# A change to a kernel

A Trainium2 kernel in raw Bass. Each change is traced through the code before it is run; then its result is given, and at the end why.

## The inputs

From the reference program:

~~~python
D_MODEL = 1024
BATCH = 1
SEQ = 512
DEPTH = 2
HEAD_DIM = 64
ROPE_THETA = 10000.0
EPS = 1e-6
NEG_INF = -1e30
Q_BLOCK = 128
MLA_HEADS = 8
MLA_Q_RANK = 256
MLA_KV_RANK = 128
MLA_NOPE_DIM = 64
MLA_ROPE_DIM = 32
MLA_V_DIM = 64
DIL_PATTERNS = ((128, 1), (512, 4), (2048, 16))
DIL_HEADS_PER_GROUP = 4
DIL_HEADS = DIL_HEADS_PER_GROUP * len(DIL_PATTERNS)
BAND_BLOCK = 128
NA_HEADS = 8
NA_KH = 8
NA_KW = 16
GRID_W = 64
N_BRANCH = 3
D_FF = -(-(8 * D_MODEL) // (3 * 256)) * 256
A_COLS = MLA_Q_RANK + MLA_KV_RANK + MLA_ROPE_DIM
B_COLS = 3 * DIL_HEADS * HEAD_DIM
C_COLS = 3 * NA_HEADS * HEAD_DIM
G_COLS = N_BRANCH * D_MODEL
IN_COLS = A_COLS + B_COLS + C_COLS + G_COLS
IN_SPLITS = (MLA_Q_RANK, MLA_Q_RANK + MLA_KV_RANK, A_COLS, A_COLS + B_COLS, A_COLS + B_COLS + C_COLS)
A_OUT = MLA_HEADS * MLA_V_DIM
B_OUT = DIL_HEADS_PER_GROUP * HEAD_DIM
C_OUT = NA_HEADS * HEAD_DIM
N_MIXERS = 2
N_RET = (DEPTH + 1) // 2
N_LRU = DEPTH // 2
RET_HEADS = D_MODEL // 256
def setup_inputs(seed=0):
    out = dict(first_inputs(seed))
    for name, value in second_inputs(seed + 1).items():
        if name != "x":
            out[name + "_2"] = value
    return out
def setup_inputs(seed=0):
    import zlib
    import numpy as np
    out = dict(_drawn_inputs(seed))
    spreads = {}
    factors = {'g_mix': 7.623, 'g_q': 8.0, 'g_kv': 8.0, 'lru_gate_b_2': 23.541, 'g_ffn': 3.283}
    for name, (base, spread) in spreads.items():
        noise = np.random.default_rng([zlib.crc32(name.encode()), seed]).standard_normal(out[name].shape)
        drawn = base * np.exp(spread * noise) if base else spread * noise
        out[name] = __import__('jax').numpy.asarray(drawn.astype(out[name].dtype))
    for name, factor in factors.items():
        out[name] = (out[name] * factor).astype(out[name].dtype)
    return out
~~~

## The kernel

This version passes the check below. Parts that the changes do not touch are left out, as marked.

~~~python
import numpy as np
from contextlib import ExitStack
import concourse.bass as bass
from concourse import mybir
P = 128
S = 512
D = 1024
DEPTH = 2
EPS = 1e-6
NEG = -1e30
KD = D // P
NT = S // P
# ... lines 13 to 31 left out
BANKS = 8
# ... lines 33 to 38 left out
BAND_AT = {"B0": 0, "B0 ends": 2 * P, 1: 3 * P, 2: 4 * P}
# ... lines 40 to 49 left out
TAIL = 3
# ... lines 51 to 84 left out
POST_NORMS = [("post", 0), ("post2", 0), ("post", 1), ("post2", 1)]
def ending(name, layer):
    if name == "post2":
        return [(("f2", layer), "down", 1, m) for m in range(KD)], HALF_F
    return ([("lo", 1, m) for m in range(KD)], 6) if layer else ([("ro", 1, m) for m in range(KD)], 2 * NT)
# ... lines 90 to 93 left out
def early():
    keys, _ = ending("post", 0)
    return [(key, k, None) for key in keys[:NT] for k in range(NT)]
TURN_AT = 3 * NT
def boundary(name, layer):
    keys, n = ending(name, layer)
    first, done = opening(name, layer), 0
    if (name, layer) == ("post", 0):
        done = NT
        for key in keys[NT:]:
            for k in range(done):
                yield key, k, None
    for key in keys:
        for k in range(done, n - TAIL):
            yield key, k, None
    for half in range(2):
        for m, key in enumerate(keys):
            for k in range(n - TAIL, n):
                yield key, k, half
            if half and m in (1, 3):
                yield ("sum" if m == 1 else "spread", name, layer, 0), None, 0
    for half in range(2):
        for k in range(KD):
            for key in first:
                yield key, k, half
            if first and half == 0 and k in (3, 5):
                yield ("sum" if k == 3 else "spread", name, layer, 1), None, 1
    if not first:
        yield ("sum", name, layer, 1), None, 1
        yield ("spread", name, layer, 1), None, 1
def first_uses(steps):
    return [(key, k) for key, k, half in steps if k is not None and half != 1]
# ... lines 126 to 139 left out
def attention_pieces(l):
# ... lines 141 to 158 left out
        at, width = (B_AT, DIL_HEADS * HEAD) if br == "B" else (C_AT, NA_HEADS * HEAD)
# ... lines 160 to 166 left out
    for kind, m, b in gate_steps():
# ... lines 168 to 170 left out
        elif kind == "pr":
            many(out, (l, "pr", m, b), (name, l), range(kt), cols(m * P, P))
    for (_, _, m), k in abreast_order([(l, "wo", m) for m in range(KD)], KD):
        out.append(((l, "wo", m, k), ("w_o", l), k, cols(m * P, P)))
    return out
def ffn_pieces(tag, gate, up, up_at, down, idx):
# ... lines 177 to 184 left out
    def downs(half):
        for m in range(KD):
            many(out, (tag, "down", half, m), (down, idx), range(HALF_F * half, HALF_F * (half + 1)), cols(m * P, P))
# ... lines 188 to 193 left out
def step_piece(key, k):
# ... lines 195 to 198 left out
    if key[0] in ("lu", "ly"):
        return "lru_w_in_2", 0, k, cols((LRU_W if key[0] == "lu" else 0) + key[1] * P, P)
    if key[1] == "down":
        return "ffn_w_out_2", key[0][1], HALF_F + k, cols(key[3] * P, P)
    return "ffn_w_in_2", key[0][1], k, cols((D_FF if key[1] == "up1" else 0) + key[2] * P, P)
def all_pieces():
# ... lines 205 to 210 left out
        for part, at in (("rq", 0), ("rk", RET_HEADS * RET_DK)):
# ... lines 212 to 215 left out
        for part, at in (("rv", 2048), ("rg", 4096)):
# ... lines 217 to 222 left out
    def steps(some):
        for key, k in first_uses(some):
            name, idx, row, c = step_piece(key, k)
            out.append((key + (k,), (name, idx), row, c))
    steps(early())
    steps(boundary("post", 0))
# ... lines 229 to 236 left out
    steps(boundary("post2", 0))
# ... lines 238 to 250 left out
    steps(boundary("post", 1))
    out += ffn_pieces(("f2", 1), "ffn_w_in_2", "ffn_w_in_2", D_FF, "ffn_w_out_2", 1)
    steps(boundary("post2", 1))
    return out
def token_major_key(key):
    return key[0] in ("rv", "rg") or (len(key) > 1 and key[1] == "v")
def pack_plan():
    at, unit, col = {}, 0, 0
    pieces = all_pieces()
    tails = {ending(*norm)[0][0] + (ending(*norm)[1] - TAIL,) for norm in POST_NORMS}
    for key, _, _, c in pieces:
# ... lines 262 to 264 left out
        at[key] = (unit, col, w)
# ... lines 266 to 294 left out
def cell_pair(br, g, j):
    n = n_cells(br, g)
    first = 2 * (j // n)
    return [(2 * j + side, first + side, j % n) for side in range(2)]
# ... lines 299 to 356 left out
class Plan:
    def __init__(self):
        self.index = {}
# ... lines 360 to 362 left out
        self.banks = []
        self.before = []
        self.last = {}
        self.turn = 0
        self.shared = BANKS
    def take(self):
        bank = self.turn % self.shared
        self.turn = bank + 1
        return bank
    def add(self, key, owner, bank=None):
        if bank is None:
            bank = self.take()
        j = len(self.owner)
        self.index[key] = j
        self.count[owner] = self.count.get(owner, 0) + 1
        self.owner.append(owner)
        self.ordinal.append(self.count[owner])
        self.banks.append(bank)
        self.before.append(self.last.get(bank))
        self.last[bank] = j
def make_plan():
    p = Plan()
    def ffn(tag):
        name = "ffn" if tag[0] == "f1" else "pre2"
        first = 0 if tag[0] == "f1" else 1
        begun = opening("post", tag[1]) if first else []
        for half in range(2):
            for f in range(HALF_F * half, HALF_F * (half + 1)):
                if (tag, "up0", f) not in begun:
                    p.add((tag, "up0", f), "act")
                if f == first + 1:
                    p.add(("spread", name, tag[1]), "norm")
                if (tag, "up1", f) not in begun:
                    p.add((tag, "up1", f), "dve")
                if f == first:
                    p.add(("sum", name, tag[1]), "norm")
            for m in range(0 if first and half else KD):
                p.add((tag, "down", half, m), "act" if first else "dve")
# ... lines 401 to 406 stand in the diff
                p.add(key, "norm" if key[0] == "sum" else "scaled", bank)
                if key[0] == "spread" and half == 0:
                    own = {x: p.take() for x in first}
            elif key in first:
# ... lines 411 to 419 stand in the diff
        p.add(("sum", "mix", l), "norm")
        def turned(group):
            for f in range(2):
                p.add((l, "yt") + group + (f,), "dve")
        def latent_chain(m):
            if m == 0:
                p.add(("spread", "mix", l), "norm")
            if m == 2:
                p.add(("sum", "kv", l), "norm")
                p.add(("sum", "q", l), "norm")
                p.add((l, "krot"), "dve")
            if m == 3:
                p.add(("spread", "kv", l), "dve")
                p.add(("spread", "q", l), "dve")
        def attend(br, g, part):
            for kind, j in attention_steps(br, g, part):
                if kind == "V":
                    for t in [j] if turns_v(br, g) else v_tiles(j):
                        p.add((l, "vt" if turns_v(br, g) else "v", br, g, t), "dve" if br == "C" else "act")
                    continue
# ... lines 440 to 446 left out
                for u, i, t in cell_pair(br, g, j):
                    if kind == "S":
                        p.add((l, br, g, "S", u), "act" if br == "A" else "dve")
                    elif kind == "T":
                        p.add((l, br, g, "T", u), t_owner(u))
                    elif ends_head(br, g, j):
                        p.add((l, br, g, "O", i), "dve", SHARED + i % 2)
        for j, (br, g) in enumerate(GROUPS):
            for m in range(n_dense(br, g)):
# ... lines 456 to 461 left out
                elif m < 4:
                    p.add((l, "qk", br, g, m), "act" if br == "B" else "dve")
                elif turns_v(br, g):
# ... lines 465 to 469 left out
                elif m < LAG_O:
# ... lines 471 to 475 left out
        for kind, m, b in gate_steps():
            if kind == "tail":
                attend(*GROUPS[-1], m)
            elif kind == "end":
# ... lines 480 to 485 left out
    for layer in range(2):
        if layer == 0:
            def ret_qk(h):
                for part in ("rq", "rk"):
                    for d in range(2):
                        p.add((part, h, d), "dve")
                        if h == 0 and part == "rq":
                            for name in ("final", "pre"):
                                p.add(("spread" if d else "sum", name, 0), "norm")
# ... lines 495 to 513 left out
        else:
            p.add(("lu", 2), "dve")
            p.add(("sum", "pre", 1), "norm")
            p.add(("lu", 3), "dve")
            p.add(("spread", "pre", 1), "norm")
# ... lines 519 to 535 left out
        cross("post2", layer)
# ... lines 537 to 571 left out
    for i, (key, in_sbuf) in enumerate(out):
# ... lines 573 to 577 left out
def tables():
# ... lines 579 to 585 left out
    def rotation(first, half, n):
        r = np.zeros((P, P), f)
        for base in first:
# ... lines 589 to 607 left out
    half = RET_DK // 2
# ... lines 609 to 623 left out
def build(nc, x_t, weights, vec_dram, fixed_dram, block1_dram, bands_dram, ret_dram, rpb_dram, o_nat, s_nat, out_t):
    plan = make_plan()
    pieces, piece_at, n_units = pack_plan()
    hi_at, lo_at = split_order()
    with ExitStack() as ctx:
        def sb(name, width, dt=F32):
            return ctx.enter_context(nc.sbuf_tensor(name, [P, width], dt))
        def sem(name):
            return ctx.enter_context(nc.semaphore(name))
# ... lines 633 to 650 left out
        banks = [ctx.enter_context(nc.psum_tensor(f"bank{i}", [P, S], F32)) for i in range(BANKS)]
# ... lines 652 to 667 left out
        act_freed = sem("act_freed")
        dve_freed = sem("dve_freed")
# ... lines 670 to 673 left out
        freed_by = {"latent": latent_freed, "act": act_freed, "dve": dve_freed, "norm": norm_freed, "gelu": gelu_freed,
# ... lines 675 to 738 left out
        def bank(key):
            return banks[plan.banks[plan.index[key]]]
        def wait_acc(eng, key):
            eng.wait_ge(acc_ready, plan.index[key] + 1)
        def freed_count(j):
            return plan.ordinal[j] * (KD if plan.owner[j] == "scaled" else 1)
        def wait_freed(eng, key):
            j = plan.index[key]
            eng.wait_ge(freed_by[plan.owner[j]], freed_count(j))
# ... lines 748 to 762 left out
        RAW = 0
# ... lines 764 to 775 left out
        raw = [tile(RAW + m) for m in range(KD)]
# ... lines 777 to 786 left out
        for layer in range(2):
            norms += [(n, layer, 8) for n in ("pre", "post", "pre2", "post2")]
        sq_at, scaled_at, n_sq, n_sc, n_inv = {}, {}, 0, 0, 0
        summed_at, inverse_at = {}, {}
        for name, l, w in norms:
            if (name, l) in POST_NORMS:
# ... lines 793 to 804 left out
            for k in range(w):
# ... lines 806 to 811 left out
                elif name in ("kv", "q"):
                    n_sc += 1
                    scaled_at[name, l, k] = n_sc
        def nth_scaled(name, l, half, k):
            return 2 * KD * POST_NORMS.index((name, l)) + KD * half + k + 1
        def added_late(name, l, k):
            return (name, l) == POST_NORMS[-1] and k % 2
        def wait_x(eng, name, l, half, k):
            if (name, l) != POST_NORMS[-1]:
                eng.wait_ge(x_ready, nth_scaled(name, l, half, k))
            elif k % 2:
# ... lines 823 to 895 left out
        for layer in range(2):
            row_order += [("ly", i) for i in range(NL)] if layer else []
            row_order += [(("f2", layer), "up0", f) for f in range(NF)]
        nth_row = {key: i + 1 for i, key in enumerate(row_order)}
        def stats(br, g, i, t):
            if (br, g) == ("B", 0):
                return stat[:, 8 * t + i:8 * t + i + 1], stat[:, 8 * t + 4 + i:8 * t + 5 + i]
            cu = 16 * g + t * GH + i if br == "B" else i * NT + t
            if br == "A":
                return latent_max[:, cu:cu + 1], latent_sum[:, cu:cu + 1]
            return neg_max[:, cu:cu + 1], row_sum[:, cu:cu + 1]
        def split_ahead(before, l, br, g, j):
            n = n_pairs(br, g)
            if {"A": 5 - g, "B": n - 2 if n > 2 else 1, "C": 6}[br] <= j < n:
                before((l, br, g, "S", 2 * j), 1)
        def weight_pieces(key):
            base = key[:-1] if token_major_key(key) else key
            out = []
            while base + (len(out),) in piece_at:
                out.append(base + (len(out),))
# ... lines 916 to 923 stand in the diff
        start_pos, done_pos, piece_pos, unit_end, pos = {}, {}, {}, {}, 0
        def uses(steps):
            at = pos
            for key, k, half in steps:
                at += 1
                start_pos.setdefault(key, at)
# ... lines 930 to 938 stand in the diff
                if key[0] == "ro":
                    pos = uses(early()[TURN_AT:])
                pos = uses(crossing[key])
            if key in crossed or key in bundle_of and key not in side_by_side:
                continue
            if key == ("ryt", RET_HEADS - 1, 0):
                pos = uses(early()[:TURN_AT])
            keys = side_by_side.get(key, [key])
            if not weighty(key):
                start_pos[key] = done_pos[key] = pos = pos + 1
                continue
            per = [weight_pieces(x) for x in keys]
            assert all(per), key
            for x in keys:
                start_pos[x] = pos + 1
            own = dict(zip(keys, per))
            for x, k in abreast_order(keys, len(per[0])):
                pos += 1
                piece_pos[x, k] = done_pos[x] = pos
                unit_end[piece_at[own[x][k]][0]] = (pos, x, k, None, k == len(own[x]) - 1)
        unit_free, mid = [], 0
        for u in range(n_units):
            p, key, k, half, last = unit_end[u]
            mid += not last
            unit_free.append((p, acc_ready, plan.index[key] + 1) if last else (p, w_used, mid))
        ends_unit = {(key, k, half) for _, key, k, half, last in unit_end.values() if not last}
        def wait_unit_free(eng, u):
            eng.wait_ge(*unit_free[u][1:])
        def units_of(key):
            return piece_at[weight_pieces(key)[-1]][0] + 1
# ... lines 969 to 976 left out
        def _(sp):
# ... lines 978 to 989 left out
            for half in range(2):
                for k in range(KD):
                    wait_x(sp, "post2", 1, half, k)
# ... lines 993 to 995 left out
        def _(pool):
            steps = [0]
            def then(ins):
                steps[0] += 1
                ins.then_inc(pool_order, 1)
                pool.wait_ge(pool_order, steps[0])
# ... lines 1002 to 1009 left out
            def add_to_x(name, l, half, k):
# ... lines 1011 to 1013 left out
                nc.gpsimd.tensor_tensor(half_of(X[k], half), half_of(X[k], half), half_of(raw[k], half), ALU.add) \
                    .then_inc(x_ready, 1)
            def post_norm(name, l):
                for half in range(2):
                    first = half_of(tile(SQ2), half)
                    for k in range(1, POST_SUMMED):
# ... lines 1020 to 1022 left out
                        ins = nc.gpsimd.tensor_tensor(first, first, half_of(tile(SQ2 + k), half), ALU.add)
# ... lines 1024 to 1169 left out
            for layer in range(2):
# ... lines 1171 to 1181 left out
                post_norm("post2", layer)
        @block.scalar
        def _(act):
            steps = [0]
            split = [0]
            def then(ins):
                steps[0] += 1
                ins.then_inc(act_order, 1)
                act.wait_ge(act_order, steps[0])
            def before(key, most=n_units, limit=None):
                limit = done_pos[key] if limit is None else limit
# ... lines 1193 to 1202 left out
            def upto(key, k, half):
                before(key, limit=piece_pos[key, k, half] + 1)
# ... lines 1205 to 1234 left out
            def hi(key, dst, src, gain=None):
                halves[0] += 1
                assert hi_at[key] == halves[0], key
                if gain is None:
# ... lines 1239 to 1262 left out
            def spread_out(name, l, dst, for_queries=None):
# ... lines 1264 to 1266 left out
                if for_queries is not None:
# ... lines 1268 to 1271 left out
            def post_norm(name, l, following=None, gain=None):
                keys, n = ending(name, l)
                first = opening(name, l)
                def square_half(half, m):
                    wait_freed(act, keys[m] if half else keys[m] + ("a",))
                    square(half_of(raw[m], half), half_of(tile(SQ2 + m), half), D ** -0.5)
# ... lines 1278 to 1294 left out
                upto(keys[KD - 1], n - 1 - TAIL, None)
# ... lines 1296 to 1307 left out
                upto(keys[2], n - 1, 1)
# ... lines 1309 to 1311 left out
                upto(keys[5], n - 1, 1)
# ... lines 1313 to 1317 left out
                upto(keys[KD - 1], n - 1, 1)
# ... lines 1319 to 1323 left out
                for k in range(KD):
                    following_hi(1, k)
                    if k == 5:
                        upto(first[-1], 2, 1)
                upto(first[-1], 5, 1)
# ... lines 1329 to 1345 left out
            def attend(l, br, g, part):
                for kind, j in attention_steps(br, g, part):
# ... lines 1348 to 1377 left out
                    elif kind == "S" and br != "C":
                        split_ahead(before, l, br, g, j)
                    for u, i, t in cell_pair(br, g, j):
# ... lines 1381 to 1398 left out
                        elif kind == "T" and t_owner(u) == "act":
# ... lines 1400 to 1405 left out
            def ffn(tag, silu, hid):
# ... lines 1407 to 1410 left out
                for half in range(2):
# ... lines 1412 to 1418 left out
                    if tag[0] == "f2" and half == 0:
                        for m in range(KD):
                            copy_out((tag, "down", 0, m), raw[m])
# ... lines 1422 to 1437 left out
            for l in range(DEPTH):
                cin = [(l, "cin", m) for m in CIN]
                if l:
                    split_x("mix", l, SQ1, after_x(lambda k: (("f1", l - 1), "down", 1, k)),
# ... lines 1442 to 1457 left out
                for j, (br, g) in enumerate(GROUPS):
                    for m in range(n_dense(br, g)):
# ... lines 1460 to 1464 left out
                        elif br == "B" and m < 4:
                            rope_out(l, g, m)
                        elif turns_v(br, g):
# ... lines 1468 to 1479 left out
                for kind, m, b in gate_steps():
                    if kind == "tail":
                        attend(l, *GROUPS[-1], m)
                    elif kind == "end":
                        latent_end(l, "C", "H", 1, 1)
                    elif kind == "gate":
# ... lines 1486 to 1502 left out
            last_x = after_x(lambda k: (("f1", DEPTH - 1), "down", 1, k))
# ... lines 1504 to 1520 left out
            for layer in range(2):
                if layer == 0:
                    for h in range(RET_HEADS):
# ... lines 1524 to 1532 left out
                        if h == 1:
                            for m in range(KD):
                                copy_out(("ro", 0, m), raw[m])
                else:
# ... lines 1537 to 1553 left out
                    for n in range(LRU_BLOCKS):
# ... lines 1555 to 1595 left out
                        for m in lru_out_first(n):
                            copy_out(("lo", 0, m), raw[m])
                    for k in range(2):
                        upto(("lo", 1, KD - 1), k, None)
# ... lines 1600 to 1604 left out
                if layer == 0:
                    post_norm("post2", 0, ("pre", 1), lambda k: v("norm_g", 32 + k))
                else:
                    post_norm("post2", 1)
        @block.vector
        def _(dve):
            steps = [0]
# ... lines 1612 to 1614 left out
            def then(ins):
                steps[0] += 1
                ins.then_inc(dve_order, 1)
                dve.wait_ge(dve_order, steps[0])
            def before(key, most=n_units, limit=None):
                limit = done_pos[key] if limit is None else limit
# ... lines 1621 to 1632 left out
            def lo(key, dst, src, hi_part):
# ... lines 1634 to 1639 left out
                else:
                    ins.then_inc(dve_freed, 1)
            def during(keys, k):
                before(keys[-1], limit=piece_pos[keys[-1], k] + 1)
            def upto(key, k, half):
                before(key, limit=piece_pos[key, k, half] + 1)
            def spread_used(name, l):
                nc.vector.tensor_copy(small[:, 483:484], bank(("spread", name, l))[:, 0:1]).then_inc(dve_freed, 1)
# ... lines 1648 to 1656 left out
                rows_done[0] += 1
                assert nth_row[key] == rows_done[0], key
                nc.vector.tensor_tensor(b[:, :], b[:, :], rb[:, :], ALU.mult).then_inc(row_scaled, 1)
            def rb_ready(name, l):
                before(("spread", name, l))
                wait_freed(dve, ("spread", name, l))
            def scale_latent(name, l, src, gain):
                b = group(("spread", name, l))
                for k in range(len(src)):
                    nc.vector.scalar_tensor_tensor(out=src[k], in0=src[k], scalar=v(*gain(k)), in1=b[:, :],
                                                   op0=ALU.mult, op1=ALU.mult).then_inc(scaled, 1)
                dve.wait_ge(scaled, scaled_at[name, l, len(src) - 1])
                spread_used(name, l)
            def latent_lo(name, l, src, act_tile):
                for k in range(len(src)):
                    lo(("h", name, l, k), part(act_lo, act_tile + k), src[k], part(act_hi, act_tile + k))
            def post_norm(name, l, gain, following=None, next_gain=None):
                keys, n = ending(name, l)
                first = opening(name, l)
                def evict(half, m):
# ... lines 1677 to 1683 stand in the diff
                    key = ("sum", name, l, half)
                    before(key)
                    wait_freed(dve, key)
                    two = slice(2 * half, 2 * half + 2)
                    nc.vector.reciprocal(rstd[:, two], std[:, two]).then_inc(inverse_ready, 1)
                def scale(half, k):
                    own = half_of(raw[k], half)
                    nc.vector.scalar_tensor_tensor(out=own, in0=own, scalar=v(*gain(k)),
                                                   in1=half_of(bank(("spread", name, l, half)), half),
                                                   op0=ALU.mult, op1=ALU.mult).then_inc(raw_scaled, 1)
                    if added_late(name, l, k):
                        dve.wait_ge(raw_scaled, nth_scaled(name, l, half, k))
                        nc.vector.tensor_tensor(half_of(X[k], half), half_of(X[k], half), own, ALU.add) \
                            .then_inc(x_late, 1)
                def following_lo(half, k):
                    key = ("h",) + following + (k, half)
                    dve.wait_ge(hi_ready, hi_at[key])
                    halves[0] += 1
                    assert lo_at[key] == halves[0], key
# ... lines 1703 to 1714 stand in the diff
                evict(1, 1)
                inverse_root(0)
                evict(1, 2)
                evict(1, 3)
                wait_acc(dve, ("spread", name, l, 0))
                if not following:
                    for j in range(2 * KD):
                        if j == KD - 1:
                            inverse_root(1)
                        if j == KD:
                            wait_acc(dve, ("spread", name, l, 1))
                        scale(j // KD, j % KD)
                        if j < NT:
                            evict(1, NT + j)
                    return
                scale(0, 0)
                upto(keys[2], n - 1, 1)
                evict(1, 4)
                scale(0, 1)
                following_lo(0, 0)
# ... lines 1735 to 1741 left out
                upto(keys[5], n - 1, 1)
# ... lines 1743 to 1745 left out
                upto(keys[KD - 1], n - 1, 1)
# ... lines 1747 to 1758 left out
                for k in (2, 5):
                    upto(first[-1], k, 1)
# ... lines 1761 to 1769 left out
            def rotate(l, br, g, m):
                if m < n_rotated(br) and br == "A":
                    b = group((l, "rot", br, g, m))
                    nc.vector.tensor_tensor(rotated(br, m), b[:, :], c("sin_a"), ALU.mult).then_inc(dve_freed, 1)
                elif m < n_rotated(br):
# ... lines 1775 to 1794 left out
            def scores(l, br, g, u, i, t):
                key = (l, br, g, "S", u)
                b = group(key, step=True)
                if br == "A":
                    neg, _ = stats(br, g, i, t)
# ... lines 1800 to 1805 left out
                if strided(br, g):
                    mask = bands[:, BAND_AT[g]:BAND_AT[g] + P]
                    for n in range(NT):
                        neg, _ = stats(br, g, i, n)
# ... lines 1810 to 1812 left out
                    ins.then_inc(dve_freed, 1)
                    return
                w = cell_width(br, g, t)
                neg, _ = stats(br, g, i, t)
                src, dst = b[:, 0:w], masked[:, 0:w]
                if br == "B":
                    at = BAND_AT["B0" if t else "B0 ends"]
# ... lines 1820 to 1830 left out
                nc.vector.tensor_tensor_reduce(dst, src, mask, -(HEAD ** -0.5) if br == "B" else -1.0, FILL_MAX,
                                               ALU.add, ALU.min, neg).then_inc(dve_freed, 1)
            def output(l, br, g, i):
# ... lines 1834 to 1838 left out
                nc.vector.tensor_copy(OB[:, g or 1, :, at], b).then_inc(dve_freed, 1)
# ... lines 1840 to 1873 left out
            def latent_end(l, br, kind, g, two):
                y = latent_out(two)
                if kind == "E":
                    both = slice(2 * NT * two, 2 * NT * (two + 1))
                    last = 2 * NT * (two + 1) - 1
                    if br == "A":
                        wait_freed(dve, (l, "A", g, "S", last))
                    else:
                        dve.wait_ge(probs_ready, nth_probs(l, br, g, last))
# ... lines 1883 to 1885 left out
                    elif (br, g) == ("C", 0):
# ... lines 1887 to 1893 left out
                elif kind == "Y":
# ... lines 1895 to 1903 left out
                elif kind == "L":
                    i = YT_TILE[br, g] + two
                    lo((l, "yt", br, g, two), part(act_lo, i), y, part(act_hi, i))
            def attend(l, br, g, part):
                for kind, j in attention_steps(br, g, part):
                    if kind == "V":
# ... lines 1910 to 1912 left out
                        elif br == "C":
                            b = group((l, "vt", br, g, j), step=True)
                            nc.vector.tensor_copy(V[:, :, j * P:(j + 1) * P],
                                                  b[:, :].rearrange("p (t d) -> p t d", t=NT)).then_inc(dve_freed, 1)
                        elif not turns_v(br, g):
# ... lines 1918 to 1926 left out
                    for u, i, t in cell_pair(br, g, j):
                        if kind == "S":
                            scores(l, br, g, u, i, t)
                        elif kind == "T" and t_owner(u) == "dve":
# ... lines 1931 to 1933 left out
                            nc.vector.tensor_copy(turned_probs_out(br, g, u, t), turned_probs_in(br, b, w)) \
                                .then_inc(dve_freed, 1)
                        elif kind == "O" and ends_head(br, g, j):
# ... lines 1937 to 1941 left out
            def ffn(tag, silu, hid, following=None):
# ... lines 1943 to 1946 left out
                for half in range(2):
                    for f in range(HALF_F * half, HALF_F * (half + 1)):
# ... lines 1949 to 1953 left out
                        nc.vector.tensor_tensor(tile(hid + f % 2), b[:, :], tile(silu + f % 2), ALU.mult) \
                            .then_inc(dve_freed, 1)
# ... lines 1956 to 1958 left out
                    for m in range(KD if tag[0] == "f1" else 0):
                        key = (tag, "down", half, m)
                        b = group(key)
                        then(nc.vector.tensor_tensor(b[:, :], b[:, :], rb[:, :], ALU.mult))
                        nc.vector.tensor_tensor(X[m], X[m], b[:, :], ALU.add).then_inc(dve_freed, 1)
# ... lines 1964 to 1978 left out
            for l in range(DEPTH):
# ... lines 1980 to 1982 left out
                for m in CIN:
                    b = group((l, "cin", m))
                    if m < 3:
                        nc.vector.tensor_tensor(latents[m], b[:, :], rb[:, :], ALU.mult).then_inc(dve_freed, 1)
                    else:
                        nc.vector.tensor_tensor(tile(KRAW), b[:, :], rb[:, :], ALU.mult).then_inc(dve_freed, 1)
                for j, (br, g) in enumerate(GROUPS):
# ... lines 1990 to 1993 left out
                    for m in range(n_dense(br, g)):
                        if br == "A" and m == 0:
# ... lines 1996 to 1998 left out
                            nc.vector.tensor_scalar(turning("A", 0), b[:, :], MLA_QK ** -0.5, None, ALU.mult) \
                                .then_inc(dve_freed, 1)
                        if br == "A" and m == 2:
                            rotate(l, br, g, 1)
                        if br == "A" and m:
# ... lines 2004 to 2007 left out
                            ins.then_inc(dve_freed, 1)
                        if br == "C" or m >= 4 and turns_v(br, g):
                            last = (br, m) == ("C", 5)
                            b = group((l, "qk", br, g, m) if m < 4 else (l, "vf", br, g, m - 4), step=last)
# ... lines 2012 to 2014 left out
                            nc.vector.tensor_tensor(laid_out(br, dst), tiles_of(br, b[:, :]), tiles_of(br, by),
                                                    ALU.mult).then_inc(dve_freed, 1)
# ... lines 2017 to 2024 left out
                        if j == 0 and m == 2:
                            b = group((l, "krot"))
                            nc.vector.tensor_tensor(tile(KT2), b[:, :], c("sin_a"), ALU.mult).then_inc(dve_freed, 1)
# ... lines 2028 to 2042 left out
                for kind, m, i in gate_steps():
# ... lines 2044 to 2059 left out
                    if i == 0:
                        nc.vector.tensor_tensor(md, b[:, :], gate, ALU.mult).then_inc(dve_freed, 1)
# ... lines 2062 to 2064 left out
                    nc.vector.tensor_tensor(kr[:, :], b[:, :], gate, ALU.mult).then_inc(dve_freed, 1)
# ... lines 2066 to 2072 left out
                for m in range(KD):
                    b = group((l, "wo", m), step=m == KD - 1)
                    nc.vector.tensor_tensor(X[m], X[m], b[:, :], ALU.add).then_inc(dve_freed, 1)
# ... lines 2076 to 2081 left out
            for layer in range(2):
                if layer == 0:
# ... lines 2084 to 2088 left out
                    def ret_rope(h):
                        for i, name in enumerate(("rq", "rk")):
                            b = group((name, h, 0))
                            then(nc.vector.tensor_tensor(tm[0], b[:, :], cosr, ALU.mult))
                            nc.vector.tensor_tensor(tm[2], b[:, :], sinr, ALU.mult).then_inc(dve_freed, 1)
                            b = group((name, h, 1))
                            then(nc.vector.tensor_tensor(tm[1], b[:, :], sinr, ALU.mult))
                            nc.vector.tensor_tensor(tm[3], b[:, :], cosr, ALU.mult).then_inc(dve_freed, 1)
# ... lines 2097 to 2111 left out
                    for h in range(RET_HEADS):
                        for kt in range(NT):
# ... lines 2114 to 2117 left out
                            nc.vector.tensor_tensor(tile(RPT + kt)[:, 0:w], b[:, 0:w], tile(RDEC)[:, 0:w], ALU.mult) \
                                .then_inc(dve_freed, 1)
                        for t in range(NT):
# ... lines 2121 to 2124 left out
                            nc.vector.scalar_tensor_tensor(out=tile(RG + t), in0=b[:, :], scalar=mv[:, 2 * t:2 * t + 1],
                                                           in1=tile(RG + t), op0=ALU.subtract, op1=ALU.mult) \
                                .then_inc(dve_freed, 1)
# ... lines 2128 to 2139 left out
                else:
                    def conv_in(i):
                        nc.vector.tensor_tensor(tile(LTMP + i % 2), group(("lu", i))[:, :], rb[:, :], ALU.mult) \
                            .then_inc(dve_freed, 1)
# ... lines 2144 to 2183 left out
                    for n in range(LRU_BLOCKS):
# ... lines 2185 to 2193 left out
                        else:
# ... lines 2195 to 2200 left out
                            elif n + 1 < LRU_BLOCKS:
# ... lines 2202 to 2226 left out
                    for k in range(2):
                        upto(("lo", 1, KD - 1), k, None)
# ... lines 2229 to 2232 left out
                if layer == 0:
                    post_norm("post2", 0, lambda k: ("norm_g", 24 + k), ("pre", 1), lambda k: v("norm_g", 32 + k))
                else:
                    post_norm("post2", 1, lambda k: ("norm_g", 32 + 24 + k))
        @block.tensor
        def _(pe):
            started = [0]
            loaded = [-1]
            in_order = [key for key in plan.index if (len(key) != 5 or key[3] != "O") and key not in crossed]
            def start_group(key):
                j = plan.index[key]
                if (len(key) != 5 or key[3] != "O") and key not in crossed:
                    assert in_order[started[0]] == key, (key, in_order[started[0]])
                    started[0] += 1
                o = plan.before[j]
                if o is not None:
                    pe.wait_ge(freed_by[plan.owner[o]], freed_count(o))
                return bank(key)
            def piece(key):
                unit, at, w = piece_at[key]
                if unit > loaded[0]:
                    loaded[0] = unit
# ... lines 2255 to 2264 stand in the diff
            def feature_major(key, rhs, rows=P):
                b = start_group(key)
                keys = weight_pieces(key)
                for k, pk in enumerate(keys):
                    w = piece(pk)
                    mm = product(b[0:rows, :], w, rhs(k), k == 0, k == len(keys) - 1)
                    piece_used(mm, key, k)
                mm.then_inc(acc_ready, 1)
            def abreast(keys, rhs):
                outs = {}
                n = len(weight_pieces(keys[0]))
                moving = {}
                for key, k in abreast_order(keys, n):
                    if k not in moving:
                        moving[k] = rhs(k)
                    if k == 0:
                        outs[key] = start_group(key)
                    w = piece(key + (k,))
                    mm = product(outs[key][0:w[0].shape[1], :], w, moving[k], k == 0, k == n - 1)
                    piece_used(mm, key, k)
                    if k == n - 1:
                        mm.then_inc(acc_ready, 1)
            def token_major(key, lhs):
                b = start_group(key)
                keys = weight_pieces(key)
                for k, pk in enumerate(keys):
                    w = piece(pk)
                    mm = product(b[:, 0:w[0].shape[1]], [tile_t(x, key[-1]) for x in lhs(k)], w, k == 0,
# ... lines 2293 to 2295 left out
            def tokens_abreast(keys, lhs):
                n = len(weight_pieces(keys[0]))
                for k, pk in enumerate(weight_pieces(keys[0])):
                    w = piece(pk)
                    for key in keys:
                        b = bank(key) if k else start_group(key)
                        mm = product(b[:, :], [tile_t(x, key[-1]) for x in lhs(k)], w, k == 0, k == n - 1)
# ... lines 2303 to 2311 left out
            def norm_sum(name, l, sq, n=KD):
# ... lines 2313 to 2318 left out
                if (name, l) in BY_HALVES:
                    pe.wait_ge(sq_added, BY_HALVES.index((name, l)) + 1)
# ... lines 2321 to 2331 left out
                    mm = nc.tensor.transpose(tile_t(b, t), inv[:, t:t + 1].to_broadcast([P, P]), c("ident"))
                mm.then_inc(acc_ready, 1)
            def post_sum(name, l, half):
                b = start_group(("sum", name, l, half))
                parts = [SQ2] + list(range(SQ2 + POST_SUMMED, SQ2 + KD))
                pe.wait_ge(sq_summed, summed_at[name, l, half])
                pe.wait_ge(sq_ready, sq_at[name, l, KD - 1, half])
                for t in range(2 * half, 2 * half + 2):
                    for i in parts:
                        mm = nc.tensor.matmul(b[:, t:t + 1], tile_t(tile(i), t), c("ones")[:, 0:1], start=i == parts[0],
                                              stop=i == parts[-1])
                mm.then_inc(acc_ready, 1)
            def post_spread(name, l, half):
                b = start_group(("spread", name, l, half))
                pe.wait_ge(inverse_ready, inverse_at[name, l, half])
                for t in range(2 * half, 2 * half + 2):
                    mm = nc.tensor.transpose(tile_t(b, t), rstd[:, t:t + 1].to_broadcast([P, P]), c("ident"))
                mm.then_inc(acc_ready, 1)
            def steps(some, moving):
                for key, k, half in some:
                    if k is None:
# ... lines 2353 to 2372 stand in the diff
                b = start_group(key)
                for t in range(NT):
                    mm = nc.tensor.transpose(tokens(b[:, :], t), src(t), c("ident"))
                mm.then_inc(acc_ready, 1)
            def h_part(k):
                return part(h_hi, k), part(h_lo, k)
            def h_first(name, l):
                def rhs(k):
                    pe.wait_ge(lo_ready, lo_at["h", name, l, k])
                    return h_part(k)
                return rhs
            def act_part(i):
                return part(act_hi, i), part(act_lo, i)
            def scan_part(i):
                return scan_hi(i), scan_lo(i)
            def rotation(l, br, g, m):
                key = (l, "rot", br, g, m)
                wait_freed(pe, (l, "qr", g))
                b = start_group(key)
                nc.tensor.matmul(b[:, :], c("rot_a"), turning(br, m), start=True, stop=True) \
# ... lines 2393 to 2412 left out
            def attend(l, br, g, part):
                for kind, j in attention_steps(br, g, part):
# ... lines 2415 to 2425 left out
                    if br == "A" and kind == "O":
                        (ua, ia, _), (ub, ib, _) = two
# ... lines 2428 to 2465 left out
                    if kind == "S":
                        for u, i, t in two:
# ... lines 2468 to 2472 left out
                            elif br == "B":
# ... lines 2474 to 2485 left out
                    elif kind == "T":
# ... lines 2487 to 2492 left out
                    else:
                        for u, i, t in two:
# ... lines 2495 to 2505 left out
                            elif (br, g, t) == ("B", 0, 0):
# ... lines 2507 to 2517 left out
            def ffn(tag, name, l):
                first = 1 if tag[0] == "f2" else 0
                begun = opening("post", l) if first else []
                for half in range(2):
                    for f in range(HALF_F * half, HALF_F * (half + 1)):
                        if (tag, "up0", f) not in begun:
                            feature_major((tag, "up0", f), h_first(name, l) if f == 0 else h_part)
                        if f == first + 1:
# ... lines 2526 to 2528 left out
                        if f == first:
                            norm_sum(name, l, SQ2 if first else SQ1)
                    for m in range(0 if first and half else KD):
# ... lines 2532 to 2535 left out
                        feature_major((tag, "down", half, m), hidden)
            for l in range(DEPTH):
# ... lines 2538 to 2541 left out
                for j, (br, g) in enumerate(GROUPS):
                    for m in range(n_dense(br, g)):
# ... lines 2544 to 2548 left out
                        elif m < 4:
                            feature_major((l, "qk", br, g, m), h_part)
                        elif turns_v(br, g):
# ... lines 2552 to 2571 left out
                for kind, m, i in gate_steps():
                    if kind == "tail":
                        attend(l, *GROUPS[-1], m)
                    elif kind == "end":
                        continue
                    elif kind == "gate":
                        feature_major((l, "gate", m, i), h_part)
                    else:
# ... lines 2580 to 2582 left out
                        elif m == 0:
# ... lines 2584 to 2590 left out
            for layer in range(2):
                if layer == 0:
                    def ret_qk(h):
                        for name in ("rq", "rk"):
                            for d in range(2):
# ... lines 2596 to 2600 left out
                                elif h == 0 and name == "rq":
# ... lines 2602 to 2604 left out
                    for h in range(RET_HEADS):
# ... lines 2606 to 2624 left out
                        def turned(key, k, half=None):
                            if key[2] == 0 and half != 1 or half is None and key[2] == NT:
# ... lines 2627 to 2630 left out
                        else:
                            steps(early()[:TURN_AT], turned)
# ... lines 2633 to 2635 left out
                        if h + 1 == RET_HEADS:
                            steps(early()[TURN_AT:], turned)
# ... lines 2638 to 2673 left out
                def to_pre(key, k, half):
                    if key[1] == "down":
# ... lines 2676 to 2679 left out
                steps(boundary("post", layer), to_pre2)
                ffn(("f2", layer), "pre2", layer)
                steps(boundary("post2", layer), to_pre)
def kernel(**inputs):
# ... lines 2684 to 2688 left out
    pieces, at, n_units = pack_plan()
    stream = _np.zeros((n_units, P, UNIT), _np.float32)
    for key, (name, idx), k, c in pieces:
        unit, col, _ = at[key]
# ... lines 2693 to 2707 left out
    half = NA_KW // 2
# ... lines 2709 to 2727 left out
~~~

## The check

Each version is built for the chip and then run in the instruction-level simulator with its race detector on. The run must end, and the outputs must be finite and agree with the reference within bounds. A version can fail by a data race, a semaphore race, a deadlock, NaN or inf, wrong values, a read of memory that it has not written, or a refusal by the build. The simulator fills memory that was never written with NaN and refuses most reads of bytes that still belong to an earlier tile.

## Change 1, to the kernel above

~~~diff
--- before.py
+++ after.py
@@ -401,6 +401,7 @@
     def cross(name, layer):
         keys, n = ending(name, layer)
         first = opening(name, layer)
+        closing = {}
         for key, k, half in boundary(name, layer):
             if k is None:
                 bank = p.banks[p.index[key[:3] + (0,)]] if half else None
@@ -411,9 +412,9 @@
                 if half and k == KD - 1:
                     p.add(key, "gelu" if key[0] == "ly" else "act" if key[1] == "up0" else "dve", own[key])
             elif k == n - TAIL - 1:
-                p.add(key + ("g",), "dve")
+                closing[key] = p.take()
             elif k == n - 1:
-                p.add(key if half else key + ("a",), "dve", p.banks[p.index[key + ("g",)]])
+                p.add(key if half else key + ("a",), "dve", closing[key])
     for l in range(DEPTH):
         for m in CIN:
             p.add((l, "cin", m), "dve")
@@ -916,8 +917,8 @@
             return out
         side_by_side = {keys[0]: keys for keys in bundles()}
         bundle_of = {key: keys for keys in bundles() for key in keys}
-        crossing = {ending(*norm)[0][0] + ("g",): list(boundary(*norm)) for norm in POST_NORMS}
-        crossed = {key + at for steps in crossing.values() for key, _, _ in steps for at in ((), ("a",), ("g",))}
+        crossing = {ending(*norm)[0][0] + ("a",): list(boundary(*norm)) for norm in POST_NORMS}
+        crossed = {key + at for steps in crossing.values() for key, _, _ in steps for at in ((), ("a",))}
         def weighty(key):
             return not (key[0] in ("sum", "spread", "rs", "rout", "ryt") or
                         key[1] in ("krot", "rot", "yt", "vt", "A", "B", "C"))
@@ -930,9 +931,8 @@
                 done_pos[key] = at
                 if k is not None:
                     piece_pos[key, k, half] = at
-                    last = k == len(weight_pieces(key)) - (1 if half == 1 else 1 + TAIL)
-                    group = key if half == 1 else key + ("g",)
-                    unit_end[piece_at[key + (k,)][0]] = (at, group if last else key, k, half, last and half != 0)
+                    last = half == 1 and k == len(weight_pieces(key)) - 1
+                    unit_end[piece_at[key + (k,)][0]] = (at, key, k, half, last)
             return at
         for key in plan.index:
             if key in crossing:
@@ -1677,7 +1677,7 @@
                     key = keys[m] if half else keys[m] + ("a",)
                     wait_acc(dve, key)
                     if not half:
-                        wait_freed(dve, keys[m] + ("g",))
+                        wait_freed(dve, (keys[m][0], "down", 0, m) if name == "post2" else (keys[m][0], 0, m))
                     own = half_of(raw[m], half)
                     nc.vector.tensor_tensor(own, own, half_of(bank(key), half), ALU.add).then_inc(dve_freed, 1)
                 def inverse_root(half):
@@ -1703,12 +1703,7 @@
                     nc.vector.scalar_tensor_tensor(
                         out=half_of(part(h_lo, k), half), in0=half_of(X[k], half), scalar=next_gain(k),
                         in1=f32(half_of(part(h_hi, k), half)), op0=ALU.mult, op1=ALU.subtract).then_inc(lo_ready, 1)
-                for m in range(KD):
-                    key = keys[m] + ("g",)
-                    upto(keys[m], n - TAIL - 1, None)
-                    wait_acc(dve, key)
-                    wait_freed(dve, (keys[m][0], "down", 0, m) if name == "post2" else (keys[m][0], 0, m))
-                    nc.vector.tensor_tensor(raw[m], raw[m], bank(key)[:, :], ALU.add).then_inc(dve_freed, 1)
+                upto(keys[KD - 1], n - TAIL - 1, None)
                 for m in range(KD):
                     evict(0, m)
                 evict(1, 0)
@@ -2255,10 +2250,10 @@
                     pe.wait_ge(w_ready, unit + 1)
                 at += (unit % SPLIT_SLOTS) * UNIT
                 return w_hi[:, at:at + w], w_lo[:, at:at + w]
-            def product(out, lhs, rhs, first, last):
-                nc.tensor.matmul(out, lhs[0], rhs[0], start=first, stop=False)
-                nc.tensor.matmul(out, lhs[0], rhs[1], start=False, stop=False)
-                return nc.tensor.matmul(out, lhs[1], rhs[0], start=False, stop=last)
+            def product(out, lhs, rhs, first, last, resumed=False):
+                nc.tensor.matmul(out, lhs[0], rhs[0], start=first, stop=False, skip_group_check=resumed)
+                nc.tensor.matmul(out, lhs[0], rhs[1], start=False, stop=False, skip_group_check=resumed)
+                return nc.tensor.matmul(out, lhs[1], rhs[0], start=False, stop=last, skip_group_check=resumed)
             def piece_used(mm, key, k, half=None):
                 if (key, k, half) in ends_unit:
                     mm.then_inc(w_used, 1)
@@ -2353,20 +2348,20 @@
                         (post_sum if key[0] == "sum" else post_spread)(*key[1:])
                         continue
                     n = len(weight_pieces(key))
-                    closing = key + ("g",) in plan.index
-                    ends = n - 1 if half is not None else n - TAIL - 1
-                    begins = n - TAIL if closing and half is not None else 0
-                    group = key + (("a",) if half == 0 else ("g",) if half is None else ()) if closing else key
-                    if k == begins and (closing or half == 0):
-                        start_group(group)
+                    closing = key + ("a",) in plan.index
+                    if k == 0 and half != 1:
+                        start_group(key + ("a",) if closing else key)
+                    elif closing and half and k == n - TAIL:
+                        start_group(key)
                     rhs = moving(key, k, half)
                     out = bank(key)
                     if half is not None:
                         rhs = [half_of(x, half) for x in rhs]
                         out = half_of(out, half)
-                    mm = product(out[:, :], piece(key + (k,)), rhs, k == begins, k == ends)
+                    mm = product(out[:, :], piece(key + (k,)), rhs, k == 0, k == n - 1,
+                                 closing and half == 1)
                     piece_used(mm, key, k, half)
-                    if k == ends and (half or closing):
+                    if k == n - 1 and (half or closing):
                         mm.then_inc(acc_ready, 1)
             def turn(key, src, tokens=None):
                 tokens = tokens or tile_t
~~~

### Trace

1. The hunks in order.
 - `cross`: the `("g",)` plan entry goes. `closing[key] = p.take()` reserves a PSUM bank at k = n-TAIL-1, and `("a",)` and the final key are added on that bank.
 - `crossing`/`crossed`: the anchor moves from `("g",)` to `("a",)`.
 - `uses`: `last` is now only half 1, k = n-1, so other unit ends count on `w_used`.
 - DVE `evict`: at half 0 it waits for the copy-out into `raw[m]` instead of for `g`.
 - DVE `post_norm`: eight full-width adds with their `upto`, `wait_acc` and `wait_freed` become one `upto`.
 - PE `product`: `skip_group_check`.
 - PE `steps`: one accumulation per key, started at k = 0, with `acc_ready` at k = n-1 of each half.

2. Bank numbering. Formerly `p.add(key + ("g",), "dve")` called `take()` once at k = n-TAIL-1; now `closing[key] = p.take()` does so at the same yield. The `a` and final entries have an explicit bank in both versions. The turn sequence is therefore identical, and later sum, spread and `own` banks do not move. With `shared = BANKS = 8`, keys[0..7] take eight different banks. The lines that may alter `shared` are left out; under an 8-wide turn no two keys meet.

3. Could another entry land on a reserved bank between `take` and the add of `a`? For ("post", 0), n = 8: the takes happen at k = 4 for m = 0..7, then half 0 yields k = 5, 6, 7 for each key and adds `a` at k = 7. No sum or spread appears before half 1, m = 1. Thus `before` of `a` is what `before` of `g` was, and `before` of the final key is `a`. The early groups (keys[0..3], k = 0..3) still open at k = 0 and wait on that same predecessor.

4. Is the `acc_ready` count still in plan order? PE order in half 0 is a0, a1, ..., a7; each increments at k = 7 by `if k == n - 1 and (half or closing)`. Half 1 gives key0, key1, sum, key2, key3, spread, and so on, as `boundary` yields. For opening keys, `closing` is False, half 0 gives no increment and half 1 gives one. Body steps with half None never reach n-1. The increments match the indices one for one. For ("post", 1), n = 6: body k = 0..2, tail 3..5. For post2, D_FF = 2816, so NF = 22 and HALF_F = 11: body 0..7, tail 8..10. Both follow the same pattern.

5. The `dve_freed` ordinals: eight `g` entries leave the plan and eight `.then_inc(dve_freed, 1)` leave DVE. The remaining evicts are 8 for `a` and 8 for the final keys, in the plan's relative order. Counts agree.

6. Accumulation bits. The Trainium skill's PSUM page says a start flag clears the bits of the whole bank over the written quadrants, and later matmuls add where a bit is set. At k = 0 the body writes all 512 columns, setting every bit. Half 0, k = 5..7, adds into columns 0..255 with start False; half 1 adds into 256..511 with start False, because `k == 0` is false. No matmul with start touches this bank in between. Both halves then hold the full eight-term sum.
 Body plus tail is the quantity formerly added to `raw[m]` in two steps; the DVE now adds it to the copied half once. No term is lost or doubled.

7. Does DVE read the bank while PE writes it? `evict(0, 0)` reads columns 0..255 of bank 0, and half 1 writes columns 256..511 of the same bank and quadrants, which the PSUM page names a collision even for disjoint columns. Before half 1, `elif closing and half and k == n - TAIL: start_group(key)` waits on `plan.before` = a0, that is `dve_freed` at evict(0, 0). During the rest of half 0, PE writes banks 1..7. The read at half 1 waits for `acc_ready` of the final key. The collision is closed by that `start_group`.

8. Removed waits. Formerly each full add waited for the copy-out of `raw[m]`, key `("ro", 0, m)`, `("lo", 0, m)` or `(tag, "down", 0, m)`. That wait, with the same expression, is now in `evict` under `if not half`. `evict(1, m)` comes later on DVE, after `evict(0, m)` of the same m, so both halves of `raw[m]` were written by then. The two evicts touch disjoint halves, and the old same-engine add-after-add dependency has gone.
 ACT's `square_half` still waits for `a` or the final key, and at that point the half is complete.

9. Weight units. A unit ending at a key's last body k, for example at (keys[7], 4, None), used to be released by `acc_ready` of `g`. Now `last` is False, so `ends_unit` holds (key, 4, None), and `piece_used(mm, key, k, half)` increments `w_used` with that exact tuple. `mid` counts such units in unit order and all increments come from PE. A tail unit is used in both halves; half 1 overwrites its `unit_end`, so half 0 does not release it. A unit closing at half 1, k = n-1 uses `plan.index[key]` of the final key, which exists.
 No matmul needs both increments: where `last` holds the tuple is outside `ends_unit`.

10. Anchor order: the first crossing key in `plan.index` is now keys[0] + ("a",), since nothing else is added in `cross` before it. `key[0] == "ro"` still selects the second early part. In PE, `a`, final, opening, sum and spread keys are in `crossed`, so the `in_order` assertion skips them.

11. Can the merged `upto(keys[KD - 1], n - TAIL - 1, None)` hang? It waits for PE to reach the last body piece. PE's body needs bank predecessors, units already split and its moving operands, which DVE splits before this norm's `post_norm`; no body step waits on a DVE evict of this norm, and the `g` waits are gone from PE. The old sequence ended with the same limit before `evict(0, 0)`, so the tail units that PE then needs are prepared at the same point. ACT's corresponding `upto` has the same limit. The body of `before` is left out, but the unit positions given to it keep their values.

12. Group marking. The first half's last product has stop True; half 1 resumes with start False and `skip_group_check=True`. Half 0 continues a group opened at full width on a subset of its columns, without the skip. The Trainium skill does not say how groups are checked. By the bits alone the sequence is sound, and the DVE read of columns 0..255 follows a stop. Opening keys pass False for the skip and keep their start at k = 0 in each half; half 0 of such a key is complete before half 1 clears the bits.

13. Weighing: counts, banks, release order and bits all close. The riskiest new access is the half 1 matmul resuming in a bank that DVE has just read; `start_group(key)` waiting on `a` closes it. What is left is the check of a group resumed after stop, which `skip_group_check` appears to cover. A pass is the forecast.

Verdict before the run: it passes the check (chance of passing: 84 in 100).

### Result

The version passed the check. It also gave the right result on a Trainium2 chip.

## Why change 1 passed

A near version failed with a data race:

~~~text
PsumBankConflict: PSUM bank conflict (core 0): PE WRITE(bank2) and the earlier DVE READ(bank2) both use PSUM bank 2, partitions 0-31, and nothing orders them: the earlier instruction is DVE instruction #1643 and engine PE is only synchronized with DVE instructions through #1642.
Prior Instruction I-9205 : DVE TensorTensor wait:S[act_freed]>=341 out=[dt.float32@arena_set:[[15872, 128], [1, 256]]] in=[dt.float32@arena_set:[[15872, 128], [1, 256]], dt.float32@bank2_set:[[512, 128], [1, 256]]] op=AluOpType.add  update:S[dve_freed]++1
[cut]
~~~

From that version to this one:

~~~diff
--- before.py
+++ after.py
@@ -2251,8 +2251,8 @@
                 at += (unit % SPLIT_SLOTS) * UNIT
                 return w_hi[:, at:at + w], w_lo[:, at:at + w]
-            def product(out, lhs, rhs, first, last):
-                nc.tensor.matmul(out, lhs[0], rhs[0], start=first, stop=False)
-                nc.tensor.matmul(out, lhs[0], rhs[1], start=False, stop=False)
-                return nc.tensor.matmul(out, lhs[1], rhs[0], start=False, stop=last)
+            def product(out, lhs, rhs, first, last, resumed=False):
+                nc.tensor.matmul(out, lhs[0], rhs[0], start=first, stop=False, skip_group_check=resumed)
+                nc.tensor.matmul(out, lhs[0], rhs[1], start=False, stop=False, skip_group_check=resumed)
+                return nc.tensor.matmul(out, lhs[1], rhs[0], start=False, stop=last, skip_group_check=resumed)
             def piece_used(mm, key, k, half=None):
                 if (key, k, half) in ends_unit:
@@ -2352,4 +2352,6 @@
                     if k == 0 and half != 1:
                         start_group(key + ("a",) if closing else key)
+                    elif closing and half and k == n - TAIL:
+                        start_group(key)
                     rhs = moving(key, k, half)
                     out = bank(key)
@@ -2357,5 +2359,6 @@
                         rhs = [half_of(x, half) for x in rhs]
                         out = half_of(out, half)
-                    mm = product(out[:, :], piece(key + (k,)), rhs, k == 0, k == n - 1)
+                    mm = product(out[:, :], piece(key + (k,)), rhs, k == 0, k == n - 1,
+                                 closing and half == 1)
                     piece_used(mm, key, k, half)
                     if k == n - 1 and (half or closing):
~~~

The most fragile point is the bank shared by both halves of one ending key. After half 0, DVE's `evict(0, m)` reads 256 columns of it, while PE comes back for half 1 and writes the other 256 columns of the same bank. The rule is from the Trainium skill's PSUM page: two engines in one bank and quadrant collide even at disjoint columns, so PE must be ordered after the read.

Here `elif closing and half and k == n - TAIL:` calls `start_group(key)`. The plan adds the `("a",)` entry and the final key to the same bank, so the final key's `plan.before` is the `a` entry. `pe.wait_ge(freed_by[plan.owner[o]], freed_count(o))` then holds PE until that evict's `dve_freed` increment.

The near version lacked that call. Its message names PE WRITE(bank2) against DVE READ(bank2), with PE synchronized only through DVE #1642 and the read being #1643. That read is a 256-wide add waiting on `act_freed`. This fits `evict(0, m)`, whose copy-out wait stands under `if not half`. The PE instruction is not printed, so the pairing with the first half 1 matmul is likely.

The sum stays whole because `start` is only `k == 0`.

The trace in hindsight. The forecast was right. Step 7 decided it: it found the collision at disjoint columns and closed it with the half 1 `start_group(key)`, the very line the near version lacked. Its bank 0 and banks 1..7 serve as relative labels. Recounted: body k = 4 closes at n = 8, body 0..2 at n = 6 and 0..7 at n = 11; for each norm, eight `g` entries leave the plan and eight `dve_freed` increments leave DVE.

Steps 2, 9 and 11 rest partly on left-out lines: changes to `shared`, the unit packing and the body of `before`. Step 12 left the group check open; the pass shows that it accepts this version, and the chip run separately gave the right result.

To carry over. When two PSUM accumulations are merged into one that is evicted by halves, check that PE waits for the first half's eviction before it writes the second half into the same bank and quadrants, even though the columns are disjoint.
